# A change to a kernel

A Trainium2 kernel in raw Bass. Each change is traced through the code before it is run; then its result is given, and at the end why.

## The inputs

From the reference program:

~~~python
D_MODEL = 1024
BATCH = 1
SEQ = 256
DEPTH = 2
N_MIXERS = 2
N_CONV_LAYERS = (DEPTH + 1) // 2
N_MLA_LAYERS = DEPTH // 2
N_DENSE_LAYERS = (DEPTH + 1) // 2
N_MOE_LAYERS = DEPTH // 2
CONV_WIDTH = 3
N_HEADS = 8
QK_NOPE_DIM = 128
QK_ROPE_DIM = 64
QK_HEAD_DIM = QK_NOPE_DIM + QK_ROPE_DIM
V_HEAD_DIM = 128
Q_LORA_RANK = 384
KV_LORA_RANK = 256
ROPE_THETA = 10000.0
Q_BLOCK = 128
D_FF_DENSE = 2816
N_EXPERTS = 8
TOP_K = 2
D_FF_EXPERT = 2048
EPS = 1e-6
N_A_LAYERS = (DEPTH + N_MIXERS - 1) // N_MIXERS
N_B_LAYERS = DEPTH // N_MIXERS
ATTN_HEAD_DIM = 128
ATTN_HEADS = D_MODEL // ATTN_HEAD_DIM
MOBA_BLOCK = 256
MOBA_TOPK = 3
Q_CHUNK = 128
SSM_EXPAND = 2
SSM_D_INNER = SSM_EXPAND * D_MODEL
SSM_HEAD_DIM = 64
SSM_HEADS = SSM_D_INNER // SSM_HEAD_DIM
SSM_GROUPS = 8
SSM_HEADS_PER_GROUP = SSM_HEADS // SSM_GROUPS
SSM_STATE = 128
SSM_CONV = 4
SSM_CHUNK = 128
SSM_CONV_DIM = SSM_D_INNER + 2 * SSM_GROUPS * SSM_STATE
D_FF = 2816
_drawn_inputs = setup_inputs
def setup_inputs(seed=0):
    out = dict(first_inputs(seed))
    for name, value in second_inputs(seed + 1).items():
        if name != "x":
            out[name + "_2"] = value
    return out
def setup_inputs(seed=0):
    import zlib
    import numpy as np
    out = dict(_drawn_inputs(seed))
    spreads = {}
    factors = {'mla_q_a_norm': 8.0,
     'mla_kv_a_norm': 5.093,
     'mla_q_norm': 8.0,
     'mla_k_norm': 6.369,
     'attn_q_norm_2': 5.921,
     'attn_k_norm_2': 6.226,
     'ssm_conv_b_2': 3.164,
     'ffn2_norm_2': 5.463,
     'ssm_d_2': 2.784,
     'ssm_norm_2': 10.627}
    for name, (base, spread) in spreads.items():
        noise = np.random.default_rng([zlib.crc32(name.encode()), seed]).standard_normal(out[name].shape)
        drawn = base * np.exp(spread * noise) if base else spread * noise
        out[name] = __import__('jax').numpy.asarray(drawn.astype(out[name].dtype))
    for name, factor in factors.items():
        out[name] = (out[name] * factor).astype(out[name].dtype)
    return out
~~~

## The kernel

This version passes the check below. Parts that the changes do not touch are left out, as marked.

~~~python
import numpy as np
import concourse.bass as bass
from concourse import mybir
from concourse.alu_op_type import AluOpType as ALU
from contextlib import ExitStack
F32 = mybir.dt.float32
F32R = mybir.dt.float32r
I32 = mybir.dt.int32
ACT = mybir.ActivationFunctionType
AX = mybir.AxisListType
P = 128
SEQ = 256
NT = SEQ // P
D = 1024
KT = D // P
# ... lines 16 to 20 left out
EXPERTS = 8
FC = 256
# ... lines 23 to 37 left out
def program(nc, a, out):
    ctx = ExitStack()
    with ctx:
        def sb(name, shape, dt=F32):
            return ctx.enter_context(nc.sbuf_tensor(name, shape, dt))
        def sem(name):
            return ctx.enter_context(nc.semaphore(name))
# ... lines 45 to 52 left out
        actA_hi = sb("actA_hi", [P, KT, SEQ], F32R)
        actA_lo = sb("actA_lo", [P, KT, SEQ], F32R)
        actB_hi = sb("actB_hi", [P, KT, SEQ], F32R)
        actB_lo = sb("actB_lo", [P, KT, SEQ], F32R)
        hT_hi = sb("hT_hi", [P, 2 * SEQ], F32R)
        hT_lo = sb("hT_lo", [P, 2 * SEQ], F32R)
        h_tok = sb("h_tok", [P, NT, FC])
        silu_g = sb("silu_g", [P, NT, FC])
# ... lines 61 to 66 left out
        n_rstd = sb("n_rstd", [P, 10, NT])
# ... lines 68 to 79 left out
        gates = sb("gates", [P, NT, EXPERTS])
# ... lines 81 to 88 left out
        acc = ctx.enter_context(nc.psum_tensor("acc", [P, 4, 512], F32))
        gu = ctx.enter_context(nc.psum_tensor("gu", [P, 2, 512], F32))
        tp = ctx.enter_context(nc.psum_tensor("tp", [P, 2, 512], F32))
        banks6 = [acc[:, 0], acc[:, 1], acc[:, 2], acc[:, 3], gu[:, 0], gu[:, 1]]
# ... lines 93 to 108 left out
        norm_sum = sem("norm_sum")
        norm_rstd = sem("norm_rstd")
        norm_tok = sem("norm_tok")
        tp_full = sem("tp_full")
# ... lines 113 to 118 stand in the diff
        V_FFN1, V_MIX2, V_FFN2 = (0, 61), (0, 77), (0, 93)
        V_SCONV, V_SBIAS, V_SNORM = (1, 0), (2, 0), (2, 32)
        def col(v, n):
            return vecs[:, v[0], v[1] + n:v[1] + n + 1]
# ... lines 123 to 126 left out
        class Stage:
            def __init__(self, kind, kw):
                self.kind = kind
                self.s0, self.u0, self.h0, self.x0, self.c0, self.m = [count[k] for k in (
                    "slab", "tp", "hi", "x", "chunk", "norm")]
                self.gate, self.up, self.down, self.C = kw.get("gate"), kw.get("up"), kw.get("down"), kw.get("C")
                self.scale, self.experts, self.gates = kw.get("scale"), kw.get("experts"), kw.get("gates")
# ... lines 134 to 140 left out
                self.before = self.after = None
        stages = []
        count = dict(slab=0, tp=0, hi=0, x=0, chunk=0, norm=0)
        def stage(kind, slabs=0, tp=0, hi=0, x=0, chunk=0, norm=0, **kw):
            f = Stage(kind, kw)
            for k, n in zip(("slab", "tp", "hi", "x", "chunk", "norm"), (slabs, tp, hi, x, chunk, norm)):
                count[k] += n
            stages.append(f)
        def ffn_stage(gate, up, down, scale, experts=1, gates=None):
            C = gate.shape[-1] // FC
            stage("ffn", slabs=3 * C * experts, tp=C * experts, hi=C * experts, x=2 * experts, chunk=C * experts,
# ... lines 152 to 168 left out
        A, B = (actA_hi, actA_lo), (actB_hi, actB_lo)
# ... lines 170 to 228 left out
        stages_used = stages
        for f, after in zip(stages, stages[1:]):
            if after.kind == "attention":
                f.attention = after
        for before, f, after in zip([None] + stages[:-1], stages, stages[1:] + [None]):
# ... lines 234 to 309 left out
        banks_pair = [acc[:, 0:2, :], acc[:, 2:4, :], gu[:, :, :]]
# ... lines 311 to 315 left out
        def positions(e, f, fn):
# ... lines 317 to 319 left out
            if f.experts > 1:
                with e.Fori(0, f.experts - 1) as ex:
                    for k in range(2, 3 * C + 2):
                        fn(k, 0, ex)
# ... lines 324 to 330 stand in the diff
            for k in range(2 + 6 * trips, 3 * C):
                fn(k, 0, 0)
        def ffn_kind(f, k, ex):
            if k < 2:
                return ("up_a", "up_b")[k], 0
# ... lines 336 to 341 stand in the diff
                    fn(k, ex, first, last, parity)
            body(0, True, False, 0)
            with e.Fori(0, EXPERTS // 2 - 1) as i:
                body(2 * i + 1, False, False, 1)
                body(2 * i + 2, False, False, 0)
            body(EXPERTS - 1, False, True, 1)
# ... lines 348 to 355 left out
        def _(sp):
# ... lines 357 to 360 left out
            def in_cols(w, c0, n, kts):
                kh = (kts[0] + kts[-1] + 1) // 2 if len(kts) > 1 else None
                def halves(slot):
                    v = slot[:, 0:len(kts) * n].rearrange("p (k n) -> p k n", n=n)
                    src = w.rearrange("(k p) n -> p k n", p=P)
                    if kh is None:
                        h = n // 2
                        return [(v[:, :, 0:h], src[:, kts[0]:kts[-1] + 1, c0:c0 + h]),
                                (v[:, :, h:n], src[:, kts[0]:kts[-1] + 1, c0 + h:c0 + n])]
                    a0 = kh - kts[0]
                    cols = slice(c0, c0 + n) if isinstance(c0, int) else bass.ds(c0, n)
# ... lines 372 to 374 left out
            def ffn_loads(f):
                def at(k, i, ex):
# ... lines 377 to 381 left out
                    def halves(slot):
# ... lines 383 to 386 left out
                        k0 = 0 if kind == "up_a" else 4
# ... lines 388 to 396 left out
            for f in stages_used:
                if f.kind == "conv_in":
                    for n in range(12):
                        c0 = (1024, 2048, 0)[n % 3] + 256 * (n // 3)
# ... lines 401 to 434 left out
            for n in range(2):
                cs = slice(512 * n, 512 * (n + 1))
                sp.wait_ge(x_ready, x_total - 1 + n)
                sp.dma_start(out.rearrange("(t p) d -> p t d", p=P)[:, :, cs], x[:, :, cs]).then_inc(out_done, 16)
            sp.wait_ge(out_done, 32)
        @block.gpsimd
        def _(pool):
            def root(f):
# ... lines 443 to 445 left out
                pool.tensor_tensor(n_rstd[:, f.m, :], n_ms[:, f.m, :], n_half[:, 0:NT], ALU.pow).then_inc(norm_rstd, 1)
# ... lines 447 to 476 left out
            for f in stages_used:
                if f.kind == "router":
                    for e in range(EXPERTS):
                        pool.memset(rank8[:, :, e:e + 1], float(EXPERTS - e)).then_inc(rank_ready, 1)
# ... lines 481 to 520 left out
        def _(act):
            def split_hi(base, k, i, per):
# ... lines 523 to 525 left out
                act.activation(whi[:, n0 % SPLIT], raw[:, n0 % RAW], ACT.Copy).then_inc(slab_hi, 1)
# ... lines 527 to 536 left out
            def norm_hi(f, bs):
                v, g0 = f.gain
                for b in bs:
                    act.wait_ge(tp_full, f.u0 + b + 1)
                    for j in range(2):
                        r = act.activation(actA_hi[:, 2 * b + j, :], tp[:, (f.u0 + b) % 2, j * SEQ:(j + 1) * SEQ],
                                           ACT.Copy, scale=col(v, g0 + 2 * b + j))
                    r.then_inc(tp_hi, 1)
            def norm_early(f):
                if f is not None:
                    norm_hi(f, (0, 1))
            def norm_late(f):
                if f is not None:
                    norm_hi(f, (2, 3))
                    squares(f)
            def norm(f):
# ... lines 553 to 557 left out
                    norm_hi(f, (0, 1))
                if not f.late:
                    norm_hi(f, (2, 3))
                    if f.deferred:
# ... lines 562 to 570 stand in the diff
                    if k == 0:
                        norm_late(f.before)
# ... lines 573 to 587 stand in the diff
                C = f.C
                v, g0 = V_FFN, KT
                def operand(e, kt, parity):
                    if kt == 0:
                        act.wait_ge(gathered, e + 1)
                    r = act.activation(xg_hi[parity][:, kt * P:(kt + 1) * P],
                                       acc[:, 2 + kt // 4, (kt % 4) * P:(kt % 4 + 1) * P], ACT.Copy, scale=col(v, g0 + kt))
                    if kt % 4 == 3:
                        r.then_inc(xg_hi_done, 1)
                def result(e):
                    act.activation(yg, acc[:, 0:2, :], ACT.Copy).then_inc(yg_done, 1)
                def at(k, ex, first, last, parity):
                    kind, c = ffn_kind(f, k, ex)
                    ahead(f.s0, k, 0, C // 2 * ex)
                    if k == 2 and not first:
                        used(act, f.s0, 1, 0, C // 2 * ex)
# ... lines 604 to 610 stand in the diff
                        bank = tp[:, (f.u0 + t) % 2]
                        if t == 3:
                            act.activation(put, bank[:, 2 * P:4 * P], ACT.Copy)
                        act.activation(hT_hi[:, 0:2 * P], bank[:, 0:2 * P], ACT.Copy).then_inc(tp_hi, 1)
# ... lines 615 to 620 left out
                used(act, f.s0, 3 * C * EXPERTS - 1)
                result(EXPERTS - 1)
# ... lines 623 to 632 left out
            def heads_scaled(f, w, t):
                act.wait_ge(f.sems["qk_root"], w + 1)
                for h in range(HEADS):
                    v = f.mem["qk"][w][:, t, h, 0:QK_NOPE if f.n == 1 and w else f.Dh]
                    r = act.activation(v, v, ACT.Copy, scale=qk_rstd[:, w, t * HEADS + h:t * HEADS + h + 1])
                r.then_inc(f.sems["qk_scaled"], 1)
            def attention(f):
# ... lines 640 to 663 left out
                for h in range(HEADS + 1):
                    if h < HEADS:
                        act.wait_ge(q["head_pT"], h + 1)
                        act.activation(mem["pT"][:, h * 384:(h + 1) * 384], gu[:, h % 2, 0:384],
                                       ACT.Copy).then_inc(q["head_pcopy"], 1)
                    if h:
                        act.wait_ge(q["head_o"], h)
                        act.activation(actB_hi[:, h - 1, :], acc[:, (h - 1) % 4, 0:SEQ], ACT.Copy).then_inc(q["head_ohi"], 1)
            def ssm_in(f):
                def silu_conv(p):
                    act.wait_ge(sx_conv, p + 1)
                    if 2 <= p < 8:
                        act.wait_ge(tp_full, f.u0 + p - 1)
# ... lines 677 to 680 left out
                for n in range(25):
                    ahead(f.s0, n)
                    if n == 0:
# ... lines 684 to 686 left out
                        act.activation(dt_heads, gu[0:SSM_HEADS, 0, 0:SEQ], ACT.Copy).then_inc(dt_copied, 1)
                    elif n <= 16:
# ... lines 689 to 698 left out
                        if p == 1:
                            act.wait_ge(dt_ready, 1)
                            act.activation(dt_exp, dt_abs, ACT.Exp, scale=-1.0).then_inc(dt_e, 1)
                    if n == 17:
# ... lines 703 to 706 left out
                        act.wait_ge(tp_full, f.u0 + 8)
                        act.drain()
                    if n >= 17 and (n - 17) % 2:
                        c = (n - 17) // 2
                        used(act, f.s0, n)
                        act.activation(ssm_z[:, :, 512 * c:512 * (c + 1)], banks_pair[(c + 2) % 3], ACT.Silu).then_inc(sz_silu, 1)
            def ssd(f):
# ... lines 714 to 719 left out
                for n in range(16):
# ... lines 721 to 727 left out
                    act.activation(cb_buf[n % 2], gu[:, 0, 0:P], ACT.Copy).then_inc(sd_cbe, 1)
# ... lines 729 to 734 left out
                    if t == 1:
                        act.wait_ge(sd_y, n)
                        act.activation(state, gu[:, 1, 0:256], ACT.Copy).then_inc(sd_st, 1)
# ... lines 738 to 741 left out
            def ssm_out(f):
                def hi(b):
                    act.wait_ge(tp_full, f.u0 + b + 1)
# ... lines 745 to 748 left out
                    r.then_inc(tp_hi, 1)
# ... lines 750 to 757 left out
            def tables():
# ... lines 759 to 762 left out
                act.activation(router_hi[:, :], router_w[:, :], ACT.Copy).then_inc(router_split, 1)
# ... lines 764 to 775 left out
            for f in stages_used[1:]:
# ... lines 777 to 782 left out
                elif f.kind == "router":
                    act.wait_ge(norm_rstd, f.m)
                    act.wait_ge(router_logits, 1)
                    act.activation(logits_T, acc[0:EXPERTS, 0, 0:SEQ], ACT.Copy).then_inc(router_copied, 1)
# ... lines 787 to 797 left out
                elif f.kind == "mla_down":
                    for n in range(4):
# ... lines 800 to 803 left out
                        if n % 2:
                            c = n // 2
                            used(act, f.s0, n)
                            for t in range(NT):
                                r = act.activation(mla_dn[:, t, 352 * c:352 * (c + 1)], (gu, acc)[c][:, t, 0:352], ACT.Copy,
                                                   scale=n_rstd[:, f.m - 1, t:t + 1])
                            r.then_inc(lat_full, 1)
                    for b in range(3):
                        act.wait_ge(tp_full, f.u0 + b + 1)
# ... lines 813 to 816 left out
                        r.then_inc(tp_hi, 1)
# ... lines 818 to 822 left out
                elif f.kind == "mla_up":
                    for n in range(7):
# ... lines 825 to 833 left out
                        if n < 3:
                            for t in range(NT):
                                r = act.activation(area(1408 + 1536 * t + 512 * n, 512), bank[:, t], ACT.Copy,
                                                   scale=rms[:, t:t + 1])
                        else:
                            for t in range(NT):
                                kv = bank[:, t].rearrange("p (h n) -> p h n", h=2)
                                h0 = 2 * (n - 3)
                                act.activation(mla_qk[1][:, t, h0:h0 + 2, 0:QK_NOPE], kv[:, :, 0:HEAD], ACT.Copy,
                                               scale=rms[:, t:t + 1])
# ... lines 844 to 853 left out
                elif f.kind == "qkv":
                    for n in range(12):
# ... lines 856 to 859 left out
                        if n % 2:
                            c = n // 2
                            used(act, f.s0, n)
                            for t in range(NT):
                                r = act.activation(qkv[:, t, 512 * c:512 * (c + 1)], banks_pair[(c + 2) % 3][:, t], ACT.Copy,
                                                   scale=n_rstd[:, f.m - 1, t:t + 1])
# ... lines 866 to 871 left out
                elif f.kind == "conv_in":
                    for n in range(12):
                        ahead(f.s0, n)
                        g = n // 3
                        if n % 3 == 0:
                            used(act, f.s0, n)
                            act.activation(cT, banks6[n % 3], ACT.Copy).then_inc(conv_c, 1)
                        if n % 3 == 2:
                            act.wait_ge(conv_g, g + 1)
                            act.activation(actB_hi[:, 2 * g:2 * g + 2, :].rearrange("p b n -> p (b n)"), gT,
                                           ACT.Copy).then_inc(conv_hi, 1)
# ... lines 883 to 891 left out
        def _(dve):
# ... lines 893 to 900 left out
            def norm_lo(f, bs):
                v, g0 = f.gain
                for b in bs:
                    dve.wait_ge(tp_hi, f.h0 + b + 1)
                    for j in range(2):
                        r = dve.scalar_tensor_tensor(actA_lo[:, 2 * b + j, :], tp[:, (f.u0 + b) % 2, j * SEQ:(j + 1) * SEQ],
                                                     col(v, g0 + 2 * b + j),
                                                     actA_hi[:, 2 * b + j, :].bitcast(F32), ALU.mult, ALU.subtract)
                    r.then_inc(tp_read, 1)
            def norm_early(f):
                if f is not None:
                    norm_lo(f, (0, 1))
            def norm_late(f):
                if f is not None:
                    norm_lo(f, (2, 3))
            def scaled(f):
                dve.wait_ge(norm_rstd, f.m + 1)
                for t in range(NT):
                    dve.tensor_scalar(hn[:, t], x[:, t], n_rstd[:, f.m, t:t + 1], None, ALU.mult).then_inc(norm_tok, 1)
# ... lines 920 to 926 left out
            def add_half(n, source, scale=1.0):
                for t in range(NT):
                    xs = x[:, t, n * 512:(n + 1) * 512]
                    r = dve.scalar_tensor_tensor(xs, source(t), scale if isinstance(scale, float) else scale(t), xs,
                                                 ALU.mult, ALU.add)
# ... lines 932 to 940 stand in the diff
                    ahead(f.s0, k, i, C // 2 * ex)
                    if k == 0:
                        norm_late(f.before)
# ... lines 944 to 966 stand in the diff
                        used(dve, f.s0, k)
                        add_half(1, lambda t: acc[:, 2 * t + 1], f.scale)
                positions(dve, f, at)
# ... lines 970 to 1000 left out
            def attention(f):
# ... lines 1002 to 1004 left out
                scale = float(f.Dh) ** -0.5
# ... lines 1006 to 1058 left out
            def routed(f):
# ... lines 1060 to 1065 left out
                def at_expert(t, e):
                    return bass.ds(t * EXPERTS + e, 1)
# ... lines 1068 to 1075 left out
                def add(e, t):
                    dve.wait_ge(scattered, 2 * e + 1 + t)
                    dve.scalar_tensor_tensor(x[:, t], acc[:, 2:4, :].rearrange("p b n -> p (b n)"), gates[:, t, bass.ds(e, 1)],
                                             x[:, t], ALU.mult, ALU.add).then_inc(x_ready, 1)
                def at(k, ex, first, last, parity):
                    kind, c = ffn_kind(f, k, ex)
                    ahead(f.s0, k, 0, C // 2 * ex)
# ... lines 1083 to 1090 stand in the diff
                        dve.tensor_tensor(hT_lo[:, 0:2 * P], tp[:, (f.u0 + t) % 2, 0:2 * P], hT_hi[:, 0:2 * P].bitcast(F32),
                                          ALU.subtract).then_inc(tp_read, 1)
                    if not last and k == 12:
# ... lines 1094 to 1101 left out
                for n in range(2):
                    dve.wait_ge(scattered, 2 * EXPERTS - 1 + n)
                    add_half(n, lambda t: acc[:, (2, 0)[n] + t], lambda t: gates[:, t, EXPERTS - 1:])
            def router(f):
                def row(v):
                    return v.unsqueeze(2).broadcast_to([P, NT, EXPERTS])
                dve.wait_ge(router_tokens, 1)
                logits = acc[:, 2, 0:NT * EXPERTS].rearrange("p (t e) -> p t e", t=NT)
# ... lines 1110 to 1112 left out
                for t in range(NT):
                    dve.tensor_scalar(p[:, t, :], logits[:, t, :], n_rstd[:, f.m - 1, t:t + 1], None, ALU.mult)
# ... lines 1115 to 1126 left out
                dve.wait_ge(rank_ready, EXPERTS)
# ... lines 1128 to 1202 left out
            def ssm_in(f):
                def x_tokens(p):
                    dve.wait_ge(tp_full, f.u0 + p + 1)
                    dve.tensor_copy(ssm_x[:, :, 256 * p:256 * (p + 1)], tp[:, (f.u0 + p) % 2].rearrange("p (t n) -> p t n", t=NT)
                                    ).then_inc(tp_read, 1)
                for n in range(25):
                    ahead(f.s0, n)
                    if 1 <= n <= 16:
# ... lines 1211 to 1233 left out
                        if n == 10:
# ... lines 1235 to 1238 left out
                            dve.tensor_tensor(decay0, gu[:, 1, 64:96], neg_cum[:, 0:32], ALU.add).then_inc(cum_neg, 2)
# ... lines 1240 to 1283 left out
            def ssm_out(f):
# ... lines 1285 to 1291 left out
                def lo(b):
                    dve.wait_ge(tp_hi, f.h0 + b + 1)
# ... lines 1294 to 1351 left out
            dve.tensor_copy(vecs[:, :, :].rearrange("p a b -> p (a b)"), gu[:, 1, 0:3 * P]).then_inc(vecs_ready, 1)
# ... lines 1353 to 1355 left out
            for f in stages_used[1:]:
# ... lines 1357 to 1370 left out
                elif f.kind == "mla_down":
# ... lines 1372 to 1375 left out
                    for b in range(3):
                        dve.wait_ge(tp_hi, f.h0 + b + 1)
# ... lines 1378 to 1454 left out
        def _(pe):
            def wait_slab(base, k, i=0, per=0):
                pe.wait_ge(slab_split, base + k + 1 + RAW + RAW * i + RAW * per)
            def three(o, xh, xl, wh, wl, start, stop):
                pe.matmul(o, xh, wh, start=start, stop=False)
                pe.matmul(o, xh, wl, start=False, stop=False)
                return pe.matmul(o, xl, wh, start=False, stop=stop)
# ... lines 1462 to 1481 left out
            def norm_late(f):
                if f is not None:
                    norm_T(f, (2, 3))
# ... lines 1485 to 1489 left out
            def operand_ready(f, kt):
                pe.wait_ge(tp_read, f.u0 - 3 + kt // 2)
            def rows_slab(f, n, aT_hi, aT_lo, kts, width, banks, start, stop, first=False, between=None):
                sl = (f.s0 + n) % SPLIT
                w = [z[:, sl, 0:len(kts) * width].rearrange("p (k n) -> p k n", n=width) for z in (whi, wlo)]
                for j, kt in enumerate(kts):
                    if first:
                        operand_ready(f, kt)
                    if j == 2 and between:
                        between()
                    for t in range(NT):
                        ts = slice(t * P, (t + 1) * P)
                        r = three(banks[t][:, 0:width], aT_hi[:, kt, ts], aT_lo[:, kt, ts], w[0][:, j], w[1][:, j],
                                  start and j == 0, stop and j == len(kts) - 1)
                return r.then_inc(slab_used, 1)
            def cols_slab(f, n, bank, aT_hi, aT_lo, first=False):
                sl = (f.s0 + n) % SPLIT
                w = [z[:, sl].rearrange("p (k n) -> p k n", n=2 * P) for z in (whi, wlo)]
                for b in range(2):
                    bs = slice(b * P, (b + 1) * P)
                    for kt in range(KT):
                        if first and b == 0:
                            operand_ready(f, kt)
                        o = bank[:, b * SEQ:(b + 1) * SEQ]
                        pe.matmul(o, w[0][:, kt, bs], aT_hi[:, kt], start=kt == 0, stop=False)
                        pe.matmul(o, w[0][:, kt, bs], aT_lo[:, kt], start=False, stop=False)
                        r = pe.matmul(o, w[1][:, kt, bs], aT_hi[:, kt], start=False, stop=kt == KT - 1)
                return r.then_inc(slab_used, 1)
# ... lines 1518 to 1524 stand in the diff
                            r = pe.transpose(tp[:, (f.u0 + c) % 2, (2 * j + t) * P:(2 * j + t + 1) * P],
                                             h_tok[:, t, j * P:(j + 1) * P], ident[:, :])
                    r.then_inc(tp_full, 1)
                def at(k, i, ex):
                    kind, c = ffn_kind(f, k, ex)
                    per = C // 2 * ex
                    wait_slab(f.s0, k, i, per)
                    sl = (f.s0 + k) % SPLIT
                    if kind == "down":
# ... lines 1534 to 1539 stand in the diff
                            ns = slice(n * 512, (n + 1) * 512)
# ... lines 1541 to 1579 stand in the diff
                mem = f.mem
                pe.wait_ge(q["qk_done"], 4)
                def to_staging(h):
                    for w in range(2):
                        if h:
                            pe.wait_ge((q["head_q"], q["head_k"])[w], h)
                        for n, (d0, dn) in enumerate(f.parts):
                            for t in range(NT):
                                r = pe.transpose(gu[0:dn, w, n * SEQ + t * P:n * SEQ + (t + 1) * P],
# ... lines 1589 to 1602 left out
                def probs(h):
# ... lines 1604 to 1606 left out
                    for b in range(3):
                        r = pe.transpose(gu[:, h % 2, b * P:(b + 1) * P],
# ... lines 1609 to 1629 left out
            def router(f):
                pe.wait_ge(router_done, 1)
                pe.wait_ge(tp_read, f.u0)
                for kt in range(KT):
                    es = slice(kt * EXPERTS, (kt + 1) * EXPERTS)
                    r = three(acc[0:EXPERTS, 0, 0:SEQ], router_hi[:, es], router_lo[:, es], actA_hi[:, kt, :], actA_lo[:, kt, :],
# ... lines 1636 to 1638 left out
                for t in range(NT):
                    r = pe.transpose(acc[:, 2, t * EXPERTS:(t + 1) * EXPERTS], logits_T[:, t * P:(t + 1) * P],
                                     ident[0:EXPERTS, 0:EXPERTS])
# ... lines 1642 to 1649 left out
            def routed(f):
# ... lines 1651 to 1660 left out
                def scatter(n, t):
                    pe.wait_ge(yg_done, n + 1)
                    if t:
                        pe.wait_ge(x_ready, f.x0 + 2 * n + 1)
                    for b in range(2):
                        bs = slice(b * 512, (b + 1) * 512)
                        ts = slice(t * P, (t + 1) * P)
# ... lines 1668 to 1674 stand in the diff
                        r = pe.transpose(tp[:, (f.u0 + c) % 2, j * P:(j + 1) * P], h_tok[:, 0, j * P:(j + 1) * P], ident[:, :])
                    if c == 3:
                        for t in range(NT):
                            r = pe.transpose(tp[:, (f.u0 + c) % 2, (2 + t) * P:(3 + t) * P],
                                             pick[:, t * P:(t + 1) * P].bitcast(F32), ident[:, :])
                    r.then_inc(tp_full, 1)
                def at(k, ex, first, last, parity):
# ... lines 1682 to 1684 left out
                    if kind == "up_a" and c % C == 0:
# ... lines 1686 to 1688 left out
                    if kind == "down":
                        pe.wait_ge(tp_read, f.u0 + c + 1 + C * ex)
# ... lines 1691 to 1693 left out
                        for j in range(2):
                            cs = slice(j * P, (j + 1) * P)
                            for n in range(2):
                                ns = slice(n * 512, (n + 1) * 512)
                                r = three(acc[:, n], hT_hi[:, cs], hT_lo[:, cs], w[0][:, j, ns], w[1][:, j, ns],
                                          c == 0 and j == 0, c == C - 1 and j == 1)
                        r.then_inc(slab_used, 1)
                        if k != 3 * C - 1:
                            transposes(c + 1, ex)
                    else:
# ... lines 1704 to 1710 stand in the diff
                                      kind == "up_a" and kt == 0, kind == "up_b" and kt == 3)
                        r.then_inc(slab_used, 1)
                        if k == 1:
                            transposes(0, ex)
# ... lines 1715 to 1723 left out
                pe.wait_ge(yg_done, EXPERTS)
                for n in range(2):
                    ns = slice(n * 512, (n + 1) * 512)
                    for t in range(NT):
# ... lines 1728 to 1733 stand in the diff
                    pe.wait_ge(tp_read, f.u0 + p - 1)
                    for t in range(NT):
                        for b in range(2):
                            r = pe.transpose(tp[:, (f.u0 + p) % 2, (2 * t + b) * P:(2 * t + b + 1) * P],
                                             si_x[p % 2][:, b * SEQ + t * P:b * SEQ + (t + 1) * P], ident[:, :])
                    r.then_inc(tp_full, 1)
                for n in range(25):
                    wait_slab(f.s0, n)
                    if n == 0:
                        w = [z[:, f.s0 % SPLIT, 0:KT * SSM_HEADS] for z in (whi, wlo)]
                        for kt in range(KT):
                            hs = slice(kt * SSM_HEADS, (kt + 1) * SSM_HEADS)
                            operand_ready(f, kt)
                            r = three(gu[0:SSM_HEADS, 0, 0:SEQ], w[0][:, hs], w[1][:, hs], actA_hi[:, kt, :], actA_lo[:, kt, :],
                                      kt == 0, kt == KT - 1)
                        r.then_inc(slab_used, 1)
                    elif n <= 16:
# ... lines 1751 to 1753 left out
                        cols_slab(f, n, banks6[p % 3], *A)
                        if n == 1:
                            pe.wait_ge(dt_copied, 1)
                            for t in range(NT):
                                r = pe.transpose(gu[:, t, 0:SSM_HEADS], dt_heads[:, t * P:(t + 1) * P],
# ... lines 1759 to 1762 left out
                        if n == 8:
# ... lines 1764 to 1767 left out
                            pe.matmul(gu[:, 1, 64:96], ones, a_tok[:, 0:32], start=True, stop=True).then_inc(cum_full, 1)
# ... lines 1769 to 1778 left out
            def ssd(f):
                def first(n):
                    g, t = n // 2, n % 2
                    ts = slice(t * P, (t + 1) * P)
# ... lines 1783 to 1819 left out
            def ssm_out(f):
                def transposes(*bs):
                    for b in bs:
                        u = f.u0 + b
                        pe.wait_ge(sd_tok, b + 1)
                        pe.wait_ge(tp_read, u - 1)
                        for j in range(2):
                            for t in range(NT):
                                r = pe.transpose(tp[:, u % 2, (2 * j + t) * P:(2 * j + t + 1) * P],
                                                 ssm_x[:, t, (2 * b + j) * P:(2 * b + j + 1) * P], ident[:, :])
                        r.then_inc(tp_full, 1)
                transposes(0, 1)
                for n in range(8):
                    wait_slab(f.s0, n)
                    c, q4 = n // 4, n % 4
                    if n < 4:
                        pe.wait_ge(tp_read, f.u0 + 2 * n + 2)
# ... lines 1837 to 1843 left out
            pe.sem_inc(slab_used, SPLIT)
# ... lines 1845 to 1850 left out
            for f in stages_used:
# ... lines 1852 to 1899 left out
                elif f.kind == "mla_up":
                    pe.wait_ge(tp_read, f.u0 - 1)
                    for n in range(7):
                        wait_slab(f.s0, n)
                        if n == 3:
                            pe.wait_ge(tp_read, f.u0)
# ... lines 1906 to 1939 left out
~~~

## The check

Each version is built for the chip and then run in the instruction-level simulator with its race detector on. The run must end, and the outputs must be finite and agree with the reference within bounds. A version can fail by a data race, a semaphore race, a deadlock, NaN or inf, wrong values, a read of memory that it has not written, or a refusal by the build. The simulator fills memory that was never written with NaN and refuses most reads of bytes that still belong to an earlier tile.

## Change 1, to the kernel above

~~~diff
--- before.py
+++ after.py
@@ -113,6 +113,7 @@
         tp_hi = sem("tp_hi")
         tp_read = sem("tp_read")
         gu_silu = sem("gu_silu")
+        gu_half = sem("gu_half")
         gu_read = sem("gu_read")
         out_done = sem("out_done")
         V_MIX, V_FFN, V_CONV, V_QA, V_KVA = (0, 0), (0, 16), (0, 32), (0, 56), (0, 59)
@@ -324,7 +325,7 @@
                 for k in range(2, 3 * C):
                     fn(k, 0, f.experts - 1)
                 return
-            trips = (C - 1) // 2 - (f is stages_used[-1])
+            trips = (C - 1) // 2 - 1
             with e.Fori(0, trips) as i:
                 for k in range(2, 8):
                     fn(k, i, 0)
@@ -336,6 +337,9 @@
             if k == 3 * f.C - 1 and isinstance(ex, int) and ex == f.experts - 1:
                 return "down", f.C - 1
             return (("up_a", (k + 1) // 3), ("up_b", k // 3), ("down", (k - 4) // 3))[(k - 2) % 3]
+        def ends_with(f, k, ex):
+            return k == 3 * f.C - 2 and isinstance(ex, int) and ex == f.experts - 1
+        hT, hT_last = (hT_hi[:, :], hT_lo[:, :]), [v[:, 6:8, :].rearrange("p k n -> p (k n)") for v in A]
         def each_expert(e, fn):
             def body(ex, first, last, parity):
                 for k in range(0 if first else 2, 3 * (F_EXPERT // FC) + (0 if last else 2)):
@@ -562,9 +566,9 @@
                         squares(f)
             def ffn(f):
                 C = f.C
-                def t_hi(k, c, i, ex):
+                def t_hi(c, i, ex, to=hT):
                     act.wait_ge(tp_full, f.u0 + c + 1 + 2 * i + C * ex)
-                    act.activation(hT_hi[:, :], tp[:, (f.u0 + c) % 2], ACT.Copy).then_inc(tp_hi, 1)
+                    act.activation(to[0], tp[:, (f.u0 + c) % 2], ACT.Copy).then_inc(tp_hi, 1)
                 def at(k, i, ex):
                     kind, c = ffn_kind(f, k, ex)
                     ahead(f.s0, k, i, C // 2 * ex)
@@ -573,15 +577,17 @@
                     if k == 1:
                         act.wait_ge(norm_rstd, f.m)
                     if kind == "up_b":
+                        act.wait_ge(gu_half, f.c0 + c + 1 + 2 * i + C * ex)
+                        act.activation(silu_g[:, 0, :], gu[:, 0, 0:FC], ACT.Silu,
+                                       scale=n_rstd[:, f.m - 1, 0:1]).then_inc(gu_silu, 1)
                         used(act, f.s0, k, i, C // 2 * ex)
-                        for t in range(NT):
-                            r = act.activation(silu_g[:, t, :], gu[:, t, 0:FC], ACT.Silu, scale=n_rstd[:, f.m - 1, t:t + 1])
-                        r.then_inc(gu_silu, 1)
-                        if k == 1:
-                            t_hi(k, 0, 0, ex)
-                    elif kind == "down" and k != 3 * C - 1:
-                        t_hi(k, c + 1, i, ex)
-                    elif kind == "down":
+                        act.activation(silu_g[:, 1, :], gu[:, 1, 0:FC], ACT.Silu,
+                                       scale=n_rstd[:, f.m - 1, 1:2]).then_inc(gu_silu, 1)
+                    elif kind == "up_a" and k:
+                        t_hi(c - 1, i, ex)
+                    elif ends_with(f, k, ex):
+                        t_hi(C - 1, 0, ex, hT_last)
+                    elif kind == "down" and k == 3 * C - 1:
                         norm_early(f.after)
                 positions(act, f, at)
             def routed(f):
@@ -604,7 +610,7 @@
                         result(ex)
                     if kind == "up_b":
                         used(act, f.s0, k, 0, C // 2 * ex)
-                        act.activation(silu_g[:, 0, :], gu[:, c % 2, 0:FC], ACT.Silu).then_inc(gu_silu, 1)
+                        act.activation(silu_g[:, 0, :], gu[:, c % 2, 0:FC], ACT.Silu).then_inc(gu_silu, 2)
                     t = 0 if k == 1 else c + 1 if kind == "down" and k != 3 * C - 1 else None
                     if t is not None:
                         act.wait_ge(tp_full, f.u0 + t + 1 + C * ex)
@@ -932,9 +938,9 @@
                 r.then_inc(x_ready, 1)
             def ffn(f):
                 C = f.C
-                def t_lo(c, i, ex):
+                def t_lo(c, i, ex, to=hT):
                     dve.wait_ge(tp_hi, f.h0 + c + 1 + 2 * i + C * ex)
-                    dve.tensor_tensor(hT_lo[:, :], tp[:, (f.u0 + c) % 2], hT_hi[:, :].bitcast(F32),
+                    dve.tensor_tensor(to[1], tp[:, (f.u0 + c) % 2], to[0].bitcast(F32),
                                       ALU.subtract).then_inc(tp_read, 1)
                 def at(k, i, ex):
                     kind, c = ffn_kind(f, k, ex)
@@ -944,23 +950,22 @@
                     if k == 1:
                         dve.wait_ge(norm_rstd, f.m)
                     if kind == "up_b":
-                        dve.wait_ge(gu_silu, f.c0 + c + 1 + 2 * i + C * ex)
                         for t in range(NT):
-                            r = dve.scalar_tensor_tensor(h_tok[:, t, :], gu[:, t, FC:2 * FC], n_rstd[:, f.m - 1, t:t + 1],
-                                                         silu_g[:, t, :], ALU.mult, ALU.mult)
-                        r.then_inc(gu_read, 1)
-                        if k == 1:
-                            t_lo(0, 0, ex)
+                            dve.wait_ge(gu_silu, 2 * (f.c0 + c) + 1 + t + 4 * i + 2 * C * ex)
+                            dve.scalar_tensor_tensor(h_tok[:, t, :], gu[:, t, FC:2 * FC], n_rstd[:, f.m - 1, t:t + 1],
+                                                     silu_g[:, t, :], ALU.mult, ALU.mult).then_inc(gu_read, 1)
                         return
-                    if kind != "down":
+                    if kind == "up_a":
+                        if k:
+                            t_lo(c - 1, i, ex)
                         return
                     if f.gates is not None and c == C - 1:
                         used(dve, f.s0, k, i, C // 2 * ex)
                         for n in range(2):
                             add_half(n, lambda t: acc[:, 2 * t + n], lambda t: f.gates[:, t, bass.ds(ex, 1)])
-                    if k != 3 * C - 1:
-                        t_lo(c + 1, i, ex)
-                    elif f.gates is None:
+                    if ends_with(f, k, ex):
+                        t_lo(C - 1, 0, ex, hT_last)
+                    elif k == 3 * C - 1 and f.gates is None:
                         dve.wait_ge(acc_half, f.fn + 1)
                         add_half(0, lambda t: acc[:, 2 * t], f.scale)
                         norm_early(f.after)
@@ -1083,8 +1088,8 @@
                     if not first and k in (4, 6):
                         add(ex - 1, k // 5)
                     if kind == "up_b":
-                        dve.wait_ge(gu_silu, f.c0 + c + 1 + C * ex)
-                        dve.tensor_tensor(h_tok[:, 0, :], gu[:, c % 2, FC:2 * FC], silu_g[:, 0, :], ALU.mult).then_inc(gu_read, 1)
+                        dve.wait_ge(gu_silu, 2 * (f.c0 + c + 1) + 2 * C * ex)
+                        dve.tensor_tensor(h_tok[:, 0, :], gu[:, c % 2, FC:2 * FC], silu_g[:, 0, :], ALU.mult).then_inc(gu_read, 2)
                     t = 0 if k == 1 else c + 1 if kind == "down" and k != 3 * C - 1 else None
                     if t is not None:
                         dve.wait_ge(tp_hi, f.h0 + t + 1 + C * ex)
@@ -1518,7 +1523,7 @@
             def ffn(f):
                 C = f.C
                 def transposes(c, i, ex):
-                    pe.wait_ge(gu_read, f.c0 + c + 1 + 2 * i + C * ex)
+                    pe.wait_ge(gu_read, 2 * (f.c0 + c + 1) + 4 * i + 2 * C * ex)
                     pe.wait_ge(tp_read, f.u0 + c - 1 + 2 * i + C * ex)
                     for j in range(2):
                         for t in range(NT):
@@ -1534,6 +1539,7 @@
                         pe.wait_ge(tp_read, f.u0 + c + 1 + 2 * i + C * ex)
                         w = [z[:, sl].rearrange("p (j n) -> p j n", j=2) for z in (whi, wlo)]
                         last = c == C - 1
+                        h_hi, h_lo = hT_last if ends_with(f, k - 1, ex) else hT
                         if f.gates is not None and c == 0:
                             pe.wait_ge(x_ready, f.x0 + 2 * ex)
                         for n in range(2):
@@ -1541,39 +1547,51 @@
                             for j in range(2):
                                 if k == 3 * C - 1 and n and j:
                                     norm_early(f.after)
+                                if ends_with(f, k, ex) and n and not j:
+                                    transposes(C - 1, 0, ex)
                                 for t in range(NT):
                                     cs = slice((2 * j + t) * P, (2 * j + t + 1) * P)
-                                    r = three(acc[:, 2 * t + n], hT_hi[:, cs], hT_lo[:, cs],
+                                    r = three(acc[:, 2 * t + n], h_hi[:, cs], h_lo[:, cs],
                                               w[0][:, j, ns], w[1][:, j, ns],
                                               f.gates is not None and c == 0 and j == 0, last and j == 1)
                             if last and n == 0 and f.gates is None:
                                 r.then_inc(acc_half, 1)
                         r.then_inc(slab_used, 1)
-                        if k != 3 * C - 1:
-                            transposes(c + 1, i, ex)
                         return
                     w = [z[:, sl].rearrange("p (k n) -> p k n", k=4) for z in (whi, wlo)]
                     k0 = 0 if kind == "up_a" else 4
-                    if kind == "up_a":
-                        if f.c0 + c > 0:
-                            pe.wait_ge(gu_read, f.c0 + c + 2 * i + C * ex)
-                    for kt in range(4):
-                        if k < 2:
-                            operand_ready(f, k0 + kt)
-                        if k == 0 and kt == 2:
-                            norm_late(f.before)
+                    def up(t, kt):
+                        ts = slice(t * P, (t + 1) * P)
+                        return three(gu[:, t], actA_hi[:, k0 + kt, ts], actA_lo[:, k0 + kt, ts], w[0][:, kt], w[1][:, kt],
+                                     kind == "up_a" and kt == 0, kind == "up_b" and kt == 3)
+                    if k == 0:
+                        if f.c0 > 0:
+                            pe.wait_ge(gu_read, 2 * f.c0)
+                        for kt in range(4):
+                            operand_ready(f, kt)
+                            if kt == 2:
+                                norm_late(f.before)
+                            for t in range(NT):
+                                r = up(t, kt)
+                    else:
                         for t in range(NT):
-                            ts = slice(t * P, (t + 1) * P)
-                            r = three(gu[:, t], actA_hi[:, k0 + kt, ts], actA_lo[:, k0 + kt, ts], w[0][:, kt], w[1][:, kt],
-                                      kind == "up_a" and kt == 0, kind == "up_b" and kt == 3)
+                            if kind == "up_a":
+                                pe.wait_ge(gu_read, 2 * (f.c0 + c) - 1 + t + 4 * i + 2 * C * ex)
+                            for kt in range(4):
+                                if k == 1:
+                                    operand_ready(f, k0 + kt)
+                                r = up(t, kt)
+                            if kind == "up_b" and t == 0:
+                                r.then_inc(gu_half, 1)
                     r.then_inc(slab_used, 1)
+                    if kind == "up_a" and k:
+                        transposes(c - 1, i, ex)
                     if k == 1:
                         if f.gates is None:
                             pe.wait_ge(x_ready, f.x0)
                         for b in range(4 if f.gates is None else 0):
                             pe.matmul(acc[:, b].rearrange("p (a n) -> p a n", a=4), zero_r[:, :],
                                       zero_r[:, :].unsqueeze(1).broadcast_to([P, 4, P]), start=True, stop=False)
-                        transposes(0, 0, ex)
                 positions(pe, f, at)
             def attention(f):
                 q = f.sems
@@ -1668,7 +1686,7 @@
                         r = pe.matmul(acc[:, 2 + b, :], put[:, ts], yg[:, bs], start=True, stop=True)
                     r.then_inc(scattered, 1)
                 def transposes(c, ex):
-                    pe.wait_ge(gu_read, f.c0 + c + 1 + C * ex)
+                    pe.wait_ge(gu_read, 2 * (f.c0 + c + 1) + 2 * C * ex)
                     if f.u0 + c >= 2 or not isinstance(ex, int):
                         pe.wait_ge(tp_read, f.u0 + c - 1 + C * ex)
                     for j in range(2):
@@ -1704,7 +1722,7 @@
                         w = [z[:, sl].rearrange("p (k n) -> p k n", k=4) for z in (whi, wlo)]
                         k0 = 0 if kind == "up_a" else 4
                         if kind == "up_a" and (f.c0 + c >= 2 or not isinstance(ex, int)):
-                            pe.wait_ge(gu_read, f.c0 + c - 1 + C * ex)
+                            pe.wait_ge(gu_read, 2 * (f.c0 + c - 1) + 2 * C * ex)
                         for kt in range(4):
                             ks = slice((k0 + kt) * P, (k0 + kt + 1) * P)
                             r = three(gu[:, c % 2], xg_hi[parity][:, ks], xg_lo[parity][:, ks], w[0][:, kt], w[1][:, kt],
@@ -1728,6 +1746,7 @@
                         ts = slice(t * P, (t + 1) * P)
                         r = pe.matmul(acc[:, (2, 0)[n] + t, :], put[:, ts], yg[:, ns], start=True, stop=True)
                     r.then_inc(scattered, 1)
+                pe.sem_inc(gu_half, C * EXPERTS)
             def ssm_in(f):
                 def x_tokens(p):
                     pe.wait_ge(sx_silu, p + 1)
~~~

### Trace

1. Hunks in order.
 - `gu_half`: a new semaphore.
 - `positions`: `trips = (C - 1) // 2 - 1` for every dense FFN, not only the last stage.
 - `ends_with`, `hT`, `hT_last`: `hT_last` views `actA_hi`/`actA_lo` blocks 6 and 7 as [P, 512].
 - ACT ffn: silu is split per token tile, with one `gu_silu` increment each. `t_hi` moves from the down position to the next up_a, and the last chunk goes to `hT_last`.
 - ACT routed: `gu_silu` goes up by 2.
 - DVE ffn: per-tile waits and increments; `t_lo` moves likewise.
 - DVE routed: doubled wait, `gu_read` up by 2.
 - PE ffn: doubled thresholds; up loops run tile-outer, except at k = 0; `gu_half` fires after tile 0; transposes move.
 - PE routed: doubled thresholds, and `pe.sem_inc(gu_half, C * EXPERTS)` at the end.

2. Positions. D_FF 2816 and FC 256 give C = 11, so k runs 0..32. `trips` = 4. The loop covers k = 2..7 for i = 0..3, which is 24 positions, and the tail `range(2 + 6 * trips, 3 * C)` covers 26..32. By `ffn_kind`, k=2 is up_a 1, k=3 up_b 1, k=4 down 0, k=29 up_a 10, k=30 up_b 10, k=31 down 9 and k=32 down 10. `ends_with` is true only at k = 31. Would a loop trip hide it? With five trips k = 31 would have sat inside the loop; with four it is static with `ex` = 0. Every engine using `positions` changes together.

3. `gu_half` counts. PE fires it once per up_b, at `t == 0`. k = 1 takes the else branch, so chunk 0 fires it. ACT waits `f.c0 + c + 1 + 2 * i`: with c0 = 0, chunk 0 waits 1; k=3, i=2 (chunk 5) waits 6; k=30 waits 11. These match the increments.

4. `gu_silu` and `gu_read` counts. DVE waits `2 * (f.c0 + c) + 1 + t + 4 * i`: chunk 0 needs 1 then 2; chunk 10 needs 21 then 22. ACT supplies two per chunk, in tile order. PE up_a 1 waits `2 * (f.c0 + c) - 1 + t`, that is 1 before bank `gu[:, 0]` and 2 before `gu[:, 1]`. These are exactly chunk 0's tile reads. Chunk 10 waits 19 and 20. Entry k = 0 waits `2 * f.c0`, covering all earlier chunks.

5. Bank conflict on gu? ACT reads bank `gu[:, 0]` after tile 0's last up_b matmul while PE writes `gu[:, 1]`. These are separate banks, and the Trainium skill's PSUM page confines collisions to one bank and quadrant. DVE reads `gu[:, 0]` only after `gu_silu`, so ACT has left it; ACT is then on `gu[:, 1]`. PE returns to bank 0 only through `gu_read`. Each bank's accumulation starts at up_a kt 0 and ends at up_b kt 3, with 512 columns of its own, so loop order does not disturb the bits.

6. `silu_g` and `h_tok` reuse. `silu_g[:, 0]` for c+1 is written after `gu_half`(c+1), which follows up_a(c+1) tile 0, which waited for DVE's read of chunk c tile 0. Tile 1 follows by `gu_read` and then `used`. For `h_tok`, transposes(c) now run after up_a(c+1) and before up_b(c+1). DVE overwrites it only after `gu_silu`(c+1), behind `gu_half` from a later matmul. The TensorE page says matmuls complete in program order, so the transposes are done. This also covers chunk 9 (k=29) against chunk 10 (k=30).

7. hT reuse in the middle. PE: up_a 1, transposes(0), up_b 1, down 0, up_a 2, transposes(1). `t_hi(c - 1, ...)` at k=5 waits `tp_full` u0 + 2, incremented by transposes issued after down 0, so `hT_hi` is free. `hT_lo` is behind `tp_hi`. Down c waits `tp_read` u0 + c + 1, given by `t_lo(c)`. A trip adds 2 to `c` and the thresholds, so `tp` bank parity holds.

8. The end. Down 9 at k=31 uses `hT`, since `ends_with(f, 30, ex)` is false. Between its column halves PE runs transposes(10), waiting `gu_read` 2*(c0+11) and `tp_read` u0 + 9; the latter frees the bank of chunk 8. ACT and DVE then write `hT_last` while down 9 still reads `hT`: different memory. Down 10 at k=32 takes `hT_last`, since `ends_with(f, 31, ex)` holds, and waits `tp_read` u0 + 11, so both halves are written first.

9. Does `hT_last` overwrite live operands? Blocks 6 and 7 are last read by up_b 10 at k=30. transposes(10) are later on PE and their `tp_full` gates ACT, so those reads are complete. Afterwards `norm_early` writes blocks 0..3 only. Blocks 6 and 7 come from `norm_hi` with b = 3, gated by `tp_full` of transposes PE issues later than down 10 in the printed consumer (`norm_late` at k=0, kt 2). The DVE read of `hT_last[0]` precedes its `tp_read` increment, which down 10 waits for. The views are F32R like hT, and `actA_hi[...].bitcast(F32)` already feeds DVE, so the operands are legal.

10. Deadlock? At k=2 ACT runs `ahead` and then waits for PE's k=2 transposes. up_b already waits for PE at its own position through `used`, after the same `ahead`, so the depth is no deeper. transposes(0) need only DVE's k=1 product, which needs ACT's k=1 silu. At k=31 PE waits inside down 9 for DVE's k=30; DVE and ACT reach that without k=31 finishing. ACT's k=31 needs `tp_full`, which PE gives mid-position. No cycle shows; the body of `ahead` is left out.

11. Removed waits. The old k=1 transposes(0) waited `gu_read` and `tp_read`; both travel inside `transposes`. The `x_ready` wait before the acc zeroing stays. `tp_hi`, `tp_full` and `tp_read` keep order: chunks 0..10, then `norm_early`, on all three engines.

12. Routed. Increments of 2 match `2 * (f.c0 + c + 1) + 2 * C * ex`; up_a's `2 * (f.c0 + c - 1)` keeps the two-bank distance. The printed DVE code already uses an increment of 2 on `cum_neg`. Could the sequencer-only `sem_inc` of 8 * 8 = 64 satisfy an older wait? The preceding `pe.wait_ge(yg_done, EXPERTS)` depends on ACT's routed work, after its last FFN `gu_half` wait. A later FFN waits c0 + 1, counting the same 64 chunks, and gets its last step only from its own matmul. That suspicion fails.

13. Weighing. No printed line yields a race, stall or wrong value. The riskiest new access is the write of `hT_last` over live `actA` blocks; it is closed by `act.wait_ge(tp_full, ...)` behind transposes issued after up_b 10. Residual risk lies in left-out lines that might use the old `gu_read` or `gu_silu` counts. The forecast is a pass.

Verdict before the run: it passes the check (chance of passing: 87 in 100).

### Result

The version passed the check. It also gave the right result on a Trainium2 chip.

## Why change 1 passed

A near version failed with a data race:

~~~text
RaceCondition: Single-core race (core 0)
WRITE(hT_hi) without proper synchronization with prior op READ(hT_hi) which is PE instruction #1513, but this WRITE is only synchronized with PE instructions through #1511.
Prior Instruction I-8078 :  PE Matmult out=[dt.float32@acc_set+512:[[2048, 128], [1, 512]]] in=[dt.float32r@wlo_set+4608:[[6144, 128], [1, 512]], dt.float32r@hT_hi_set:[[512, 128], [1, 128]]] start_tensor_calc=False stop_tensor_calc=False tile_size=(128, 128) tile_position=(0, 0) 
[cut]
~~~

From that version to this one:

~~~diff
--- before.py
+++ after.py
@@ -340,4 +340,5 @@
         def ends_with(f, k, ex):
             return k == 3 * f.C - 2 and isinstance(ex, int) and ex == f.experts - 1
+        hT, hT_last = (hT_hi[:, :], hT_lo[:, :]), [v[:, 6:8, :].rearrange("p k n -> p (k n)") for v in A]
         def each_expert(e, fn):
             def body(ex, first, last, parity):
@@ -566,7 +567,7 @@
             def ffn(f):
                 C = f.C
-                def t_hi(c, i, ex):
+                def t_hi(c, i, ex, to=hT):
                     act.wait_ge(tp_full, f.u0 + c + 1 + 2 * i + C * ex)
-                    act.activation(hT_hi[:, :], tp[:, (f.u0 + c) % 2], ACT.Copy).then_inc(tp_hi, 1)
+                    act.activation(to[0], tp[:, (f.u0 + c) % 2], ACT.Copy).then_inc(tp_hi, 1)
                 def at(k, i, ex):
                     kind, c = ffn_kind(f, k, ex)
@@ -586,5 +587,5 @@
                         t_hi(c - 1, i, ex)
                     elif ends_with(f, k, ex):
-                        t_hi(C - 1, 0, ex)
+                        t_hi(C - 1, 0, ex, hT_last)
                     elif kind == "down" and k == 3 * C - 1:
                         norm_early(f.after)
@@ -938,7 +939,7 @@
             def ffn(f):
                 C = f.C
-                def t_lo(c, i, ex):
+                def t_lo(c, i, ex, to=hT):
                     dve.wait_ge(tp_hi, f.h0 + c + 1 + 2 * i + C * ex)
-                    dve.tensor_tensor(hT_lo[:, :], tp[:, (f.u0 + c) % 2], hT_hi[:, :].bitcast(F32),
+                    dve.tensor_tensor(to[1], tp[:, (f.u0 + c) % 2], to[0].bitcast(F32),
                                       ALU.subtract).then_inc(tp_read, 1)
                 def at(k, i, ex):
@@ -964,5 +965,5 @@
                             add_half(n, lambda t: acc[:, 2 * t + n], lambda t: f.gates[:, t, bass.ds(ex, 1)])
                     if ends_with(f, k, ex):
-                        t_lo(C - 1, 0, ex)
+                        t_lo(C - 1, 0, ex, hT_last)
                     elif k == 3 * C - 1 and f.gates is None:
                         dve.wait_ge(acc_half, f.fn + 1)
@@ -1539,4 +1540,5 @@
                         w = [z[:, sl].rearrange("p (j n) -> p j n", j=2) for z in (whi, wlo)]
                         last = c == C - 1
+                        h_hi, h_lo = hT_last if ends_with(f, k - 1, ex) else hT
                         if f.gates is not None and c == 0:
                             pe.wait_ge(x_ready, f.x0 + 2 * ex)
@@ -1550,5 +1552,5 @@
                                 for t in range(NT):
                                     cs = slice((2 * j + t) * P, (2 * j + t + 1) * P)
-                                    r = three(acc[:, 2 * t + n], hT_hi[:, cs], hT_lo[:, cs],
+                                    r = three(acc[:, 2 * t + n], h_hi[:, cs], h_lo[:, cs],
                                               w[0][:, j, ns], w[1][:, j, ns],
                                               f.gates is not None and c == 0 and j == 0, last and j == 1)
~~~

The easiest place to break is the last chunk. At k = 31 PE runs `transposes(C - 1, 0, ex)` inside down 9, at `n and not j`, so the `n` = 1 matmuls of down 9 are still to come when `tp_full` lets ACT go on. `t_hi(C - 1, 0, ex, hT_last)` therefore writes blocks 6:8 of `actA_hi`, while down 9 keeps reading `hT`. Down 10 picks the new pair through `hT_last if ends_with(f, k - 1, ex) else hT`.

The near version called `t_hi(C - 1, 0, ex)` and wrote `hT_hi`. Its message names a read of `hT_hi` by PE instruction #1513, with the write ordered only through #1511. The output `acc_set+512` is `acc[:, 1]`, that is t = 0, n = 1; `wlo` with `hT_hi` is the second matmul of `three`. #1511 is likely the last transpose, the one that carries `tp_full`. The rule comes from the message: an engine's write needs ordering after every earlier read of the same bytes by another engine. `tp_full` cannot order matmuls issued after it.

Borrowing blocks 6 and 7 is safe because their last readers, up_b 10 at k = 30, precede those transposes on PE. The Trainium skill's TensorE page says matmuls complete in program order.

The trace in hindsight. The forecast was right. Step 8 decided it: down 9 still reads `hT` while ACT and DVE fill `hT_last`. Step 9 closed the other half, the reuse of blocks 6 and 7.

Step 10 is false where it says "transposes(0) need only DVE's k=1 product": the same function also waits on `tp_read` for `f.u0 + c - 1`, which is u0 - 1 at c = 0. The conclusion stands, because `operand_ready` at k = 1 has already waited for `tp_read` to reach u0.

Step 10's deadlock check leaned on the left-out bodies of `ahead` and `used`, and step 13 left open left-out lines with old `gu_read` or `gu_silu` counts. The simulator pass settles both for this check, and the chip run gave the right result as well.

To carry over. When a producer's transposes move into the middle of a matmul group so that the next operand is prepared early, check whether the matmuls issued after the signalling transpose still read the buffer that signal lets another engine overwrite.
